# A change to a kernel

A Trainium2 kernel in raw Bass. Each change is traced through the code before it is run; then its result is given, and at the end why.

## The inputs

From the reference program:

~~~python
D_MODEL = 1024
BATCH = 1
SEQ = 256
DEPTH = 2
GRID_W = 64
CTX_LEN = 256
EPS = 1e-6
ROPE_BASE = 10000.0
MLA_HEADS = 8
MLA_Q_RANK = D_MODEL // 4
MLA_KV_RANK = D_MODEL // 8
MLA_NOPE = 64
MLA_ROPE = 32
MLA_V = 64
MLA_IN = MLA_Q_RANK + MLA_KV_RANK + MLA_ROPE
MLA_SCALE = (MLA_NOPE + MLA_ROPE) ** -0.5
Q_BLOCK = 128
CONV_DIM = D_MODEL // 2
CONV_WIDTH = 3
EVEN_IN = MLA_IN + 3 * CONV_DIM
EVEN_MIX = MLA_HEADS * MLA_V + CONV_DIM
ML_HEADS = 4
ML_DQK = D_MODEL // 8
ML_DV = D_MODEL // 4
ML_CHUNK = 64
ML_QKVG = ML_HEADS * (2 * ML_DQK + ML_DV) + 4 * ML_HEADS
ML_MIX = ML_HEADS * ML_DV
ODD_IN = ML_QKVG + ML_MIX
F_BIAS = 3.0
PEER_HEADS = 8
PEER_NKEYS = 128
PEER_N = PEER_NKEYS * PEER_NKEYS
PEER_DKEY = 256
PEER_DHALF = PEER_DKEY // 2
PEER_TOPK = 16
PEER_BLOCK = 128
HEAD_DIM = 64
N_HEADS_DIFF = 4
N_HEADS_FOX = 4
N_HEADS_SB = 4
N_HEADS_DSA = 4
N_IDX_HEADS = 8
IDX_DIM = 64
TOPK_MAX = 256
ROPE_THETA = 500000.0
ROPE_DIM = HEAD_DIM // 4
D_FF = 2816
N_BRANCH = 4
def setup_inputs(seed=0):
    out = dict(first_inputs(seed))
    for name, value in second_inputs(seed + 1).items():
        if name != "x":
            out[name + "_2"] = value
    return out
def setup_inputs(seed=0):
    import zlib
    import numpy as np
    out = dict(_drawn_inputs(seed))
    spreads = {}
    factors = {'norm2_g': 3.192,
     'mla_q_norm': 8.0,
     'mla_kv_norm': 8.0,
     'mlstm_head_g': 7.449,
     'ffn1_norm_2': 3.993,
     'mix_norm_2': 3.543,
     'lam_q1_2': 8.0,
     'lam_q2_2': 2.778,
     'lam_k2_2': 5.178,
     'diff_gain_2': 8.0,
     'b_gate_2': 22.113,
     'ffn2_norm_2': 4.916,
     'final_norm_2': 8.698}
    for name, (base, spread) in spreads.items():
        noise = np.random.default_rng([zlib.crc32(name.encode()), seed]).standard_normal(out[name].shape)
        drawn = base * np.exp(spread * noise) if base else spread * noise
        out[name] = __import__('jax').numpy.asarray(drawn.astype(out[name].dtype))
    for name, factor in factors.items():
        out[name] = (out[name] * factor).astype(out[name].dtype)
    return out
~~~

## The kernel

This version passes the check below. Parts that the changes do not touch are left out, as marked.

~~~python
import itertools
import math
from contextlib import ExitStack
import concourse.bass as bass
import numpy as np
from concourse import mybir
from concourse.alu_op_type import AluOpType as ALU
F32 = mybir.dt.float32
F32R = mybir.dt.float32r
I32 = mybir.dt.int32
U32 = mybir.dt.uint32
BF16 = mybir.dt.bfloat16
ACT = mybir.ActivationFunctionType
X = mybir.AxisListType.X
P = 128
D = 1024
KC = D // P
T = 256
TT = T // P
EPS = 1e-6
# ... lines 21 to 26 left out
PE_H, PE_K, PE_TOP = 8, 128, 16
# ... lines 28 to 48 left out
def buffer(ctx, nc, name, shape, dt=F32):
    return ctx.enter_context(nc.sbuf_tensor(Names.own(name), shape, dt))
class Chain:
    def __init__(self, engine, written):
        self.engine, self.written, self.count, self.start = engine, written, 0, 0
    def then(self, instruction):
        instruction.then_inc(self.written, 1)
        self.count = self.count + 1
        self.engine.wait_ge(self.written, self.start + self.count)
class Lazy:
    def __init__(self, engine, written):
        self.engine, self.written, self.count, self.seen = engine, written, 0, 0
# ... lines 61 to 67 left out
class Stage:
    last = []
    def __init__(self, nc):
        self.nc, self.memory, self.sems = nc, ExitStack(), []
    def __enter__(self):
        return self
    def sem(self, name):
        guard = self.nc.semaphore(Names.own(name))
        s = guard.__enter__()
        self.sems.append((guard, s))
        return s
    def sems_of(self, name, n):
        return [self.sem(f"{name}{i}") for i in range(n)]
    def sbuf(self, name, shape, dt=F32):
        return self.memory.enter_context(self.nc.sbuf_tensor(Names.own(name), shape, dt))
    def psum(self, name, shape):
        return self.memory.enter_context(self.nc.psum_tensor(Names.own(name), shape, F32))
    def begin(self):
        self.guard = self.nc.Block()
        block = self.guard.__enter__()
        old = list(Stage.last)
        @block.gpsimd
        def _(pool):
            for _, s in old:
                pool.sem_clear(s)
# ... lines 93 to 97 left out
        for guard, _ in Stage.last:
# ... lines 99 to 106 left out
    nc.tensor.matmul(halves, lhs[0], pair, start=start, stop=False, skip_group_check=True)
    return nc.tensor.matmul(halves[:, 0], lhs[1], pair[:, 0], start=False, stop=stop, skip_group_check=True)
def high_part(nc, high, src):
    return nc.scalar.activation(high, src, ACT.Copy)
def low_part(nc, low, src, high):
    return nc.vector.tensor_tensor(low, src, high.bitcast(F32), ALU.subtract)
class NormIn:
    def __init__(self, nc, st, ident, xs, tiles, spans, high, low, banks, hT=None, rows=None, tmp=None, halves=None):
        self.nc, self.ident, self.xs, self.tiles, self.spans = nc, ident, xs, tiles, spans
        self.high, self.low, self.banks, self.hT = high, low, banks, hT
# ... lines 117 to 123 stand in the diff
            self.tmp = tmp or st.sbuf("modulated", [P, 2, self.n * P])
        self.ss, self.mean, self.root, self.inv = (st.sbuf(x, [P, self.n]) for x in ("ss", "mean", "root", "inv"))
        (self.summed, self.meaned, self.rooted, self.own, self.scaled, self.turned, self.high_kept, self.split) = (
            st.sem(x) for x in ("rows_summed", "means_ready", "roots_ready", "norm_dve_wrote", "rows_scaled",
                                "rows_turned", "cols_high_kept", "cols_split"))
# ... lines 129 to 140 stand in the diff
        self.nc.gpsimd.tensor_tensor(self.inv[:, :], self.mean[:, :], self.root[:, :], ALU.pow).then_inc(self.rooted, 1)
# ... lines 142 to 160 stand in the diff
        for c in range(KC):
            if then and c >= 2:
                then(c - 2)
# ... lines 164 to 180 left out
        for part, scale, shift in self.spans:
# ... lines 182 to 191 left out
        for part, scale, shift in self.spans:
# ... lines 193 to 195 left out
    def dve_low(self, dve, c):
        nc = self.nc
        if self.shifted or self.hT is not None:
            if self.shifted:
                dve.wait_ge(self.high_kept, c + 1)
                nc.vector.tensor_copy(self.high[:, c, :], self.value(c)).then_inc(self.own, 1)
            else:
                self.dve_value(dve, c)
            dve.wait_ge(self.own, self.steps + 1 + c)
            nc.vector.tensor_tensor(self.low[:, c, :], self.value(c), self.high[:, c, :].bitcast(F32), ALU.subtract) \
                .then_inc(self.split, 1)
        else:
            dve.wait_ge(self.high_kept, c + 1)
            for part, scale, _ in self.spans:
                last = nc.vector.scalar_tensor_tensor(self.low[:, c, part], self.banks[c % len(self.banks)][:, part],
# ... lines 211 to 220 stand in the diff
            if k:
                act.wait_ge(self.squared, k)
# ... lines 223 to 230 stand in the diff
            return memory.enter_context(nc.sbuf_tensor(Names.own(name), shape, dt, side="right"))
        self.nc, self.loaded = nc, loaded
        self.parts = right("carried_parts", [P, KC, 2, T], F32R)
        self.raw = right("carried_raw", [P, 2, 2 * D])
        self.lead_high = right("lead_high", [P, D], F32R)
        self.lead_low = right("lead_low", [P, D], F32R)
class Loaded:
    def __init__(self, sems):
        self.sems, self.counts = sems, [0, 0]
class Entry:
    def __init__(self, nc, st, ident, xs, tiles):
        self.nc, self.ident, self.xs, self.tiles, self.n = nc, ident, xs, tiles, len(tiles)
        self.square = st.sbuf("square", [P, self.n, D])
        self.ss, self.mean, self.root, self.inv = (st.sbuf(x, [P, self.n]) for x in ("ss", "mean", "root", "inv"))
        self.ones = st.sbuf("ones", [P, P])
        self.diag = st.sbuf("inverse_diagonals", [P, self.n, P])
        self.inv_cols = st.sbuf("inverse_by_column", [P, self.n * P])
        self.summed, self.meaned, self.set, self.rooted, self.own, self.diag_ready, self.spread, self.kept = (
            st.sem(x) for x in ("rows_summed", "means_ready", "constants_set", "roots_ready", "entry_dve_wrote",
                                "diagonals_ready", "inverses_spread", "inverses_kept"))
# ... lines 251 to 253 left out
    def pool_root(self, pool):
        self.nc.gpsimd.memset(self.ones[:, :], 1.0).then_inc(self.set, 1)
        self.nc.gpsimd.memset(self.root[:, :], -0.5).then_inc(self.set, 1)
        pool.wait_ge(self.set, 2)
        pool.wait_ge(self.meaned, 1)
        self.nc.gpsimd.tensor_tensor(self.inv[:, :], self.mean[:, :], self.root[:, :], ALU.pow).then_inc(self.rooted, 1)
# ... lines 260 to 265 left out
        chain = Chain(dve, self.own)
# ... lines 267 to 285 left out
class HandOn:
    def __init__(self, nc, st, carry, ident, xs, tiles, banks, gain, lead):
        self.nc, self.carry, self.ident, self.xs, self.tiles = nc, carry, ident, xs, tiles
        self.banks, self.gain, self.lead = banks, gain, lead
        self.final, self.turned, self.high_kept, self.split, self.lead_ready, self.lead_split = (
            st.sem(x) for x in ("rows_final", "next_turned", "next_high_kept", "next_split", "lead_high_ready",
                                "lead_split"))
        loaded = carry.loaded
        loaded.counts = [n + 16 for n in loaded.counts]
        self.lead_loaded = loaded.counts[0]
# ... lines 296 to 324 left out
    def dve_low(self, dve, half):
        for c in range(half * KC // 2, (half + 1) * KC // 2):
            dve.wait_ge(self.high_kept, c + 1)
            self.nc.vector.scalar_tensor_tensor(self.carry.parts[:, c, 1, :], self.bank(c), self.gain[:, c:c + 1],
                                                self.carry.parts[:, c, 0, :].bitcast(F32), ALU.mult, ALU.subtract) \
                .then_inc(self.split, 1)
# ... lines 331 to 337 stand in the diff
        w_high = st.sbuf("w_high", [P, ring, D], F32R)
        w_low = st.sbuf("w_low", [P, ring, D], F32R)
        acc = [st.psum(f"acc{r}", [P, 512]) for r in range(accs)]
# ... lines 341 to 346 stand in the diff
        block = st.begin()
        s_high, s_low = h_parts
        scale_at = {3 + 2 * c: c for c in range(KC)}
        @block.sync
        def _(sp):
# ... lines 352 to 357 stand in the diff
        @block.tensor
        def _(pe):
            for b in range(nblocks):
# ... lines 361 to 363 left out
                high, low = (carry.lead_high, carry.lead_low) if b == 0 else (w_high[:, b % ring], w_low[:, b % ring])
# ... lines 365 to 421 left out
def gated_mlp(nc, ident, xs, tiles, up, nblocks, parts, down, carry, following, combine):
    W, UP = 512, 2 * parts
    NP = UP + 2
# ... lines 425 to 427 left out
        high = st.sbuf("pieces_high", [P, NP, W], F32R)
        low = st.sbuf("pieces_low", [P, NP, W], F32R)
        h_parts = carry.parts
# ... lines 431 to 438 left out
        carry.loaded.counts = [n + 16 * (nblocks // 2 - 1) for n in up_before]
        hand = HandOn(nc, st, carry, ident, xs, tiles, [psA[b][p] for b in range(2) for p in range(parts)],
                      *following) if following else None
        down_loaded = st.sems_of("down_loaded", 2)
        high_ready = st.sems_of("piece_high_ready", NP)
        split = st.sems_of("piece_split", NP)
        used = st.sems_of("piece_used", NP)
        activated, gated, gated_high, weighted, added, scaled, totals, done = (
            st.sem(x) for x in ("activated", "gated", "gated_high", "weighted", "hidden_added", "hidden_scaled",
                                "totals_ready", "sum_kept"))
        block = st.begin()
# ... lines 450 to 471 left out
        def _(pool):
            entry.pool_root(pool)
# ... lines 474 to 489 left out
            def add_last(j, s):
                pe.wait_ge(weighted, j + 3)
                for n in range(2):
                    p = UP + n
                    pe.wait_ge(split[p], j + 3)
                    for t in range(TT):
                        cut = slice(t * P, (t + 1) * P)
                        three_products(nc, psF[t][n][:, :], (g_high[:, s, cut], g_low[:, s, cut]),
                                       (high[:, p, :], low[:, p, :]), False, True).then_inc(totals, 1)
# ... lines 499 to 609 left out
    def __init__(self, nc, st, sources, raws, parts):
        self.nc, self.sources, self.raws, self.parts = nc, sources, raws, parts
        self.raw = st.sbuf("piece_raw", [P, raws, D])
        self.high = st.sbuf("piece_high", [P, parts, D], F32R)
        self.low = st.sbuf("piece_low", [P, parts, D], F32R)
        self.loaded = st.sems_of("piece_loaded", raws)
        self.high_ready, self.split, self.used = (st.sem(x) for x in ("piece_high_ready", "piece_split", "piece_used"))
        self.halves = 2 * len(sources)
# ... lines 618 to 624 left out
        b, cut = n // 2, slice(n % 2 * 512, (n % 2 + 1) * 512)
# ... lines 626 to 634 left out
        b, cut = n // 2, slice(n % 2 * 512, (n % 2 + 1) * 512)
# ... lines 636 to 640 left out
        b, cut = n // 2, slice(n % 2 * 512, (n % 2 + 1) * 512)
# ... lines 642 to 656 left out
        (c_loaded, b_loaded, rows_loaded, bias_loaded, silu_done, rows_stored, c_split, kept, cols_turned, own) = (
            st.sem(x) for x in ("c_loaded", "b_loaded", "c_rows_loaded", "bias_cols_loaded", "silu_done",
                                "silu_rows_stored", "c_split", "rows_kept", "cols_turned", "dve_wrote"))
        block = st.begin()
# ... lines 661 to 691 left out
        def _(act):
            act.wait_ge(c_loaded, 16)
            nc.scalar.activation(sc[:, :, :], cc[:, :, :], ACT.Silu).then_inc(silu_done, 1)
            act.wait_ge(silu_done, 1)
            high_part(nc, sc_high[:, :, :], sc[:, :, :]).then_inc(c_split, 1)
            act.wait_ge(rows_loaded, 16)
            nc.scalar.activation(plain_rows[:, :], plain_rows[:, :], ACT.Silu).then_inc(silu_done, 1)
            for n in range(pieces.halves):
                pieces.act_high(act, n)
# ... lines 701 to 730 left out
    tiles = [tile for g in groups for tile in g[0]]
    spans = [(slice(k * T, (k + 1) * T), g[1], g[2]) for k, g in enumerate(groups)]
    experts(nc, ident, consts, w_q, subkeys, u, v, xs, tiles, [g[3] for g in groups], spans, spilled, routed_dram,
            sparse_from, scattered_dram, following, halves)
class Arena:
    def __init__(self, stage, nc, name, size):
        self.nc, self.base, self.size = nc, nc.sbuf_base, size
        stage.sbuf(name, [P, size // 4])
    def at(self, offset, name, shape, dt=F32):
# ... lines 740 to 743 left out
        return self.nc.alloc_sbuf_tensor_at(Names.own(name), shape, dt, offset=self.base + offset)
def experts(nc, ident, consts, w_q, subkeys, u, v, xs, tiles, gate_rows, spans, spilled, routed_dram, sparse_from,
            scattered_dram=None, following=None, halves=None):
    H, K, V = PE_H, PE_TOP, 2
# ... lines 748 to 760 left out
    RR, RB, AHEAD, AR, AD = 3, 4, 3, 6, 4
# ... lines 762 to 803 left out
    with Stage(nc) as st:
        raw = st.sbuf("w_raw", [P, RR, D])
        high = st.sbuf("w_high", [P, RB, D], F32R)
        low = st.sbuf("w_low", [P, RB, D], F32R)
# ... lines 808 to 825 left out
        S = arena.at(8 * KB, "scores", [P, HP, TT, V, PE_K])
# ... lines 827 to 829 left out
        same = arena.at(24 * KB, "same", [P, V, U, K, K], BF16)
# ... lines 831 to 835 left out
        G = arena.at(0, "routing_chunk", [P, 2, NC, JC, GT])
# ... lines 837 to 873 left out
        squares = RowSquares(nc, st, xs, halves,
                             [(tiles[t], 0) for t in range(ND)]
                             + ([(tiles[GATHERED], i) for i in range(2)] if items else [])
                             + [(tiles[t], 1) for t in range(ND)])
# ... lines 878 to 894 left out
        block = st.begin()
# ... lines 896 to 972 left out
        def _(pool):
# ... lines 974 to 985 left out
            for h in range(H if SCATTERED is not None else 0):
# ... lines 987 to 990 left out
                for k in range(h * K, (h + 1) * K):
                    pool.indirect_dma_start(scattered_dram.rearrange("j i t -> (j i t)").unsqueeze(1),
# ... lines 993 to 998 stand in the diff
                pe.wait_ge(normed.split, c + 1)
# ... lines 1000 to 1450 left out
    def __init__(self, nc, st, modulate, jobs, ring, silu, junk):
        self.nc, self.m, self.jobs, self.ring, self.silu, self.junk = nc, modulate, jobs, ring, silu, junk
        self.work = [(m, g, v) for m, (g, vs) in enumerate(jobs) for v in vs]
        self.upto = [sum(len(vs) for _, vs in jobs[:m + 1]) for m in range(len(jobs))]
        self.n = len(self.work)
        self.silu_loaded, self.multiplied, self.own = (
            st.sem(x) for x in ("silu_rows_loaded", "columns_multiplied", "columns_finished"))
        self.loaded = st.sems_of("mod_w_loaded", ring.shape[1])
        self.finished = 0
# ... lines 1460 to 1466 left out
        sp.dma_start(self.ring[:, m % r, :], self.m["tiles"][self.jobs[m][0] - 2 * KC]).then_inc(self.loaded[m % r], 16)
# ... lines 1468 to 1502 left out
def even_mixer(nc, ident, consts, cols, norm, modulate, w, xs, halves):
    N, H, A, B = 2 * T, MLA_H, MLA_QD, MLA_N
# ... lines 1505 to 1513 left out
    both = (0, 1)
# ... lines 1515 to 1528 left out
    with Stage(nc) as st:
# ... lines 1530 to 1561 left out
        ring = st.sbuf("mod_w", [P, 3, D])
        silu = st.sbuf("silu_rows", [P, 2, D])
        junk = second.at(16 * KB, "products", [P, D])
        ss, mean, root, inv = (st.sbuf(x, [P, 2, 4]) for x in ("low_ss", "low_mean", "low_root", "low_inv"))
        half = st.sbuf("minus_half", [P, 2, 4])
# ... lines 1567 to 1572 left out
        squares = RowSquares(nc, st, xs, halves, [(t, i) for i in range(2) for t in range(4)])
# ... lines 1574 to 1587 left out
        block = st.begin()
# ... lines 1589 to 1637 left out
        def _(pool):
            normed.pool_root(pool)
            nc.gpsimd.memset(half[:, :, :], -0.5).then_inc(halved, 1)
            pool.wait_ge(halved, 1)
            pool.wait_ge(meaned, 1)
            nc.gpsimd.tensor_tensor(inv[:, :, :], mean[:, :, :], half[:, :, :], ALU.pow).then_inc(powered, 1)
# ... lines 1644 to 1649 stand in the diff
                w_high, w_low = pieces.pe_half(pe, n)
                if n < KR:
# ... lines 1652 to 1656 left out
                elif n < OUT:
                    j = (n - CONV) // 2
                    to = bank[3] if n < CONV else conv_bank(j)
# ... lines 1660 to 1887 left out
        def _(dve):
# ... lines 1889 to 1971 left out
            def add_rows(i):
                part = slice(i * 512, (i + 1) * 512)
                for t in range(4):
# ... lines 1975 to 1979 left out
                                                        gates[:, 1 if t < 2 else 0, part], ALU.mult))
# ... lines 1981 to 1987 stand in the diff
                normed.dve_low(dve, c)
# ... lines 1989 to 2026 left out
def mlstm(nc, ident, consts, cols, norm, modulate, w, xs, halves):
    N, H, DV = 2 * T, ML_H, ML_DV
    scale = ML_DQK ** -0.5
    AHEAD = 4
    KB = 1024
# ... lines 2032 to 2044 left out
    with Stage(nc) as st:
# ... lines 2046 to 2056 left out
        W = first.at(8 * KB, "weights", [P, 2, 2, 4, T])
# ... lines 2058 to 2072 left out
        gate = st.sbuf("gate_row", [P, D])
# ... lines 2074 to 2143 left out
        def _(pool):
# ... lines 2145 to 2147 left out
            pool.wait_ge(halved, 1)
            for h in range(H):
# ... lines 2150 to 2156 left out
                            .then_inc(decay_masked, 1)
# ... lines 2158 to 2163 stand in the diff
                w_high, w_low = pieces.pe_half(pe, n)
                if n < V:
                    m = n // 2
                    to = acc[3] if m == 0 else acc[(m - 1) % 4]
# ... lines 2168 to 2562 left out
ROTATED, BLOCKS = 17, 25
# ... lines 2564 to 2567 left out
class RopeAngles:
    STEPS = 12
    TURN = 2.0 * math.pi
    def __init__(self, nc, st, following):
        self.nc, self.f = nc, following
        self.pos = st.sbuf("positions", [P, T], I32)
        self.fr = st.sbuf("freqs", [P, 2])
        self.ang = st.sbuf("angle", [P, 2, T])
        self.turns = st.sbuf("turns", [P, 2, T])
        self.whole = st.sbuf("whole_turns", [P, 2, T], I32)
        self.landed = st.sems_of("following_landed", len(following["loads"]))
        self.pos_loaded, self.freq_loaded, self.reduced, self.sines, self.own = (
            st.sem(x) for x in ("pos_loaded", "freq_loaded", "reduced", "sines", "angles_wrote"))
# ... lines 2581 to 2592 left out
    def dve_step(self, dve, k):
# ... lines 2594 to 2624 left out
        else:
            dve.wait_ge(self.sines, 2)
# ... lines 2627 to 2633 stand in the diff
    VB = NV * KC * VAL_WIDTH // G
    BLOCKS_IN = VB + NB * KC
    group_end = [KC * VAL_WIDTH // 512 * (g + 1) - 1 for g in range(NV)] \
# ... lines 2637 to 2645 left out
    with Stage(nc) as st:
# ... lines 2647 to 2674 left out
        SS, PB = 3, 3
# ... lines 2676 to 2750 left out
        def out_bank(o):
# ... lines 2752 to 2773 stand in the diff
                    for r, stores in enumerate((2, 1, 1)):
                        sp.wait_ge(gate_stored[r], 16 * stores)
                    following.sp_load(sp, gates_dram)
                d = b - VB - 6
                if d >= 0:
                    sp.wait_ge(group_kept, NV + d + 1)
                    sp.dma_start(gates_dram[d], gate[:, d % GR, :]).then_inc(gate_stored[d % GR], 16)
            for r in range(GR):
                sp.wait_ge(gate_stored[r], 16 * len(range(r, NB * KC, GR)))
            sp.wait_ge(following.later_loaded, 16)
# ... lines 2784 to 2916 left out
        def _(act):
# ... lines 2918 to 2928 stand in the diff
                    nc.scalar.activation(vals[:, :, g * VAL_WIDTH:(g + 1) * VAL_WIDTH],
# ... lines 2930 to 3019 left out
        def _(dve):
            chain = Lazy(dve, own)
            def make_low(n):
# ... lines 3023 to 3029 stand in the diff
                chain.wrote(nc.vector.tensor_tensor(lprod[:, :, :], pairs[:, :, 0, :], pairs[:, :, 1, :], ALU.mult))
                chain.settle()
                nc.vector.tensor_scalar(diff_gain[:, :], cols[:, COLS[f"diff_{l}"]], 1.0 - LAM_INIT[l], None, ALU.mult)
# ... lines 3033 to 3256 left out
    def __init__(self, nc, memory, xs, used_gain, branch_w):
        spare = xs[:, 0:2, :].rearrange("p a d -> p (a d)")
        self.nc, self.w, self.raw0 = nc, branch_w, spare[:, 0:self.WIDTH]
        self.raw1 = buffer(memory, nc, "branch_raw_1", [P, self.WIDTH])[:, :]
        self.high, self.low = [buffer(memory, nc, x, [P, self.LED], F32R) for x in ("branch_high_0", "branch_low_0")]
        self.last_gate = used_gain[:, 0:T]
        self.gates = [spare[:, self.WIDTH + b * T:self.WIDTH + (b + 1) * T] for b in range(3)] + [self.last_gate]
        self.three = spare[:, self.WIDTH:self.WIDTH + 3 * T]
# ... lines 3265 to 3285 left out
def merge_out(nc, ident, xs, tiles, branch_w, w_out, gates_dram, yT, first, carry, gain, lead):
    NB, Y, RING, MR = 4, 10, 2, 3
    chunks = [(0, 4), (4, 6), (6, 8), (8, 10)]
    LED = FirstBranch.LED
    with Stage(nc) as st:
# ... lines 3291 to 3314 left out
        def raw_of(n):
            return (first.raw0, first.raw1)[n] if n < 2 else raw[:, n % RING, :]
# ... lines 3317 to 3336 left out
        def _(pe):
# ... lines 3338 to 3370 left out
            for half in range(2):
# ... lines 3372 to 3378 stand in the diff
                    .then_inc(paired, 1)
                pool.wait_ge(paired, n + 1)
                if n >= RING:
                    pool.wait_ge(m_split, n - RING + 1)
                nc.gpsimd.tensor_tensor(merged[:, s, :], prod[:, s, 0, :], prod[:, s, 1, :], ALU.add).then_inc(summed, 1)
        @block.scalar
        def _(act):
            def branch_high(n):
                if n >= 2:
                    act.wait_ge(w_loaded[n % RING], 16 * (n // RING))
# ... lines 3389 to 3423 left out
        def _(dve):
# ... lines 3425 to 3428 left out
            def merged_low(c):
                dve.wait_ge(m_high_ready, c + 1)
                low_part(nc, m_low[:, c % MR, :], merged[:, c % RING, :], m_high[:, c % MR, :]).then_inc(m_split, 1)
            def weigh(n):
                if n >= 1:
                    dve.wait_ge(opened, n)
                if n >= RING:
                    dve.wait_ge(summed, n - RING + 1)
                for b in range(NB):
                    dve.wait_ge(used, NB * n + b + 1)
# ... lines 3439 to 3444 stand in the diff
            def add(i, k):
                dve.wait_ge(totals, i * nt + k + 1)
                rows = xs[:, tiles[k], i * 512:(i + 1) * 512]
                nc.vector.tensor_tensor(rows, acc[i][k][:, :], rows, ALU.add).then_inc(hand.final, 1)
            for c in range(Y):
                dve.wait_ge(y_high_ready, c + 1)
                low_part(nc, y_low[:, c, :], yT[:, c, :], y_high[:, c, :]).then_inc(y_split, 1)
                if c == 3:
                    branch_low(0)
            for n in range(KC):
                if n + 1 < KC:
# ... lines 3456 to 3463 stand in the diff
                for k in range(nt):
# ... lines 3465 to 3468 left out
def hybrid_branches(nc, ident, consts, cols, w, l, xs, cos, sin, yT, gates_dram, carry, carried, following):
    with ExitStack() as ctx:
        hT = buffer(ctx, nc, "hT", [P, KC, T])
        h_parts = [buffer(ctx, nc, x, [P, KC, T], F32R) for x in ("hT_high", "hT_low")]
        qk = buffer(ctx, nc, "qk", [P, BLOCKS, T])
# ... lines 3474 to 3483 stand in the diff
    def swiglu(n, l, carry, following):
# ... lines 3485 to 3487 left out
    def into_mlp(n, l):
        return gain(f"ffn{n}_{l}"), [w[f"up{n}"][l][s] for s in range(2)]
    def into_qk(l):
# ... lines 3491 to 3497 stand in the diff
            yT = buffer(outer, nc, "branchesT", [P, 10, T])
            first = FirstBranch(nc, outer, xs, norm_f, w["branch"][l])
            hybrid_branches(nc, ident, consts, cols, w, l, xs, cos, sin, yT, gates_dram[l], carry, carried, first)
            carried = ExitStack()
            carry = Carry(nc, carried, loaded)
            merge_out(nc, ident, xs, (2, 3), w["branch"][l], w["out"][l], gates_dram[l], yT, first, carry,
# ... lines 3504 to 3510 stand in the diff
        square = st.sbuf("square", [P, n, D])
        ss, mean, root, inv = (st.sbuf(x, [P, n]) for x in ("ss", "mean", "root", "inv"))
        summed, meaned, halved, rooted, own, scaled = (
            st.sem(x) for x in ("summed", "meaned", "exponents_set", "rooted", "dve_wrote", "rows_scaled"))
        stored = st.sems_of("rows_stored", n)
        if hand:
            carry, ident, next_gain, lead = hand
# ... lines 3518 to 3522 left out
            def _(sp):
                for k, t in enumerate(tiles):
                    sp.wait_ge(scaled, k + 1)
                    sp.dma_start(out[k * P:(k + 1) * P, :], xs[:, t, :]).then_inc(stored[k], 16)
                for s in stored:
                    sp.wait_ge(s, 16)
        if hand:
            @block.sync
            def _(sp):
                for slot in range(2):
                    hand.sp_lead(sp, slot)
            @block.tensor
            def _(pe):
                for half in range(2):
# ... lines 3537 to 3574 stand in the diff
                for half in range(2):
                    hand.dve_low(dve, half)
                hand.dve_done(dve)
            else:
                dve.wait_ge(scaled, n)
def build(nc, a, out):
# ... lines 3581 to 3585 left out
    routed = [nc.dram_tensor(f"routing_dram_{l}", [PE_K // 8, P, n // 16, 8 * 16], F32, kind="Internal").ap()
              for l, n in enumerate((2 * T - P, T - P))]
    gates_dram = [nc.dram_tensor(f"gate_logits_dram_{l}", [4 * KC, P, T], F32, kind="Internal").ap() for l in range(2)]
# ... lines 3589 to 3595 stand in the diff
                 (xs[:, 2:4, :], a["x"].rearrange("(t p) d -> p t d", p=P)),
                 (iota[:, :], a["iota"]), (cols[:, :], a["vectors"])]
        consts = dict(iota=iota[:, :], iota16=iota[:, 0:PE_TOP], sel4=a["sel4"], token=a["token"], mla_rope=a["mla_rope"], mla_swap=a["mla_swap"])
# ... lines 3599 to 3603 left out
        first["gathered"] = [ctx.enter_context(nc.semaphore(f"rows_gathered{r}")) for r in range(GATHER_RING)]
# ... lines 3605 to 3617 left out
        loaded = Loaded([ctx.enter_context(nc.semaphore(f"carried_raw_loaded{r}")) for r in range(2)])
# ... lines 3619 to 3738 left out
~~~

## The check

Each version is built for the chip and then run in the instruction-level simulator with its race detector on. The run must end, and the outputs must be finite and agree with the reference within bounds. A version can fail by a data race, a semaphore race, a deadlock, NaN or inf, wrong values, a read of memory that it has not written, or a refusal by the build. The simulator fills memory that was never written with NaN and refuses most reads of bytes that still belong to an earlier tile.

## Change 1, to the kernel above

~~~diff
--- before.py
+++ after.py
@@ -117,7 +117,7 @@
         self.n = len(tiles)
         self.rows = rows or st.sbuf("normed_rows", [P, self.n, D])
         self.diag = self.rows[:, 0, 0:self.n * P].rearrange("p (k t) -> p k t", k=self.n)
-        self.halves, self.steps = halves, 5 if halves is not None else 4
+        self.state, self.steps = halves, 0 if halves is not None else 4
         self.shifted = any(shift is not None for _, _, shift in spans)
         self.moved = hT is None and self.shifted
         if self.moved:
@@ -129,12 +129,14 @@
         self.halved = st.sem("exponents_set")
     def act_squares(self, act):
         nc = self.nc
-        if self.halves is not None:
+        if self.state is not None:
             return
         for k, t in enumerate(self.tiles):
             nc.scalar.activation(self.rows[:, k, :], self.xs[:, t, :], ACT.Square, accum_out=self.ss[:, k:k + 1]) \
                 .then_inc(self.summed, 1)
     def pool_root(self, pool):
+        if self.state is not None:
+            return
         self.nc.gpsimd.memset(self.root[:, :], -0.5).then_inc(self.halved, 1)
         pool.wait_ge(self.halved, 1)
         pool.wait_ge(self.meaned, 1)
@@ -142,19 +144,18 @@
     def dve_scale(self, dve):
         nc = self.nc
         chain = Chain(dve, self.own)
-        if self.halves is not None:
-            part = self.halves[:, self.tiles[0]:self.tiles[-1] + 1, :]
-            chain.then(nc.vector.tensor_tensor(self.ss[:, :], part[:, :, 0], part[:, :, 1], ALU.add))
-        else:
+        if self.state is None:
             dve.wait_ge(self.summed, self.n)
-        nc.vector.tensor_scalar(self.mean[:, :], self.ss[:, :], 1.0 / D, EPS, ALU.mult, ALU.add).then_inc(self.meaned, 1)
-        dve.wait_ge(self.rooted, 1)
-        chain.then(nc.vector.tensor_tensor(self.root[:, :], self.inv[:, :], self.inv[:, :], ALU.mult))
-        chain.then(nc.vector.tensor_tensor(self.root[:, :], self.root[:, :], self.mean[:, :], ALU.mult))
-        chain.then(nc.vector.tensor_scalar(self.root[:, :], self.root[:, :], -0.5, 1.5, ALU.mult, ALU.add))
-        chain.then(nc.vector.tensor_tensor(self.inv[:, :], self.inv[:, :], self.root[:, :], ALU.mult))
+            nc.vector.tensor_scalar(self.mean[:, :], self.ss[:, :], 1.0 / D, EPS, ALU.mult, ALU.add) \
+                .then_inc(self.meaned, 1)
+            dve.wait_ge(self.rooted, 1)
+            chain.then(nc.vector.tensor_tensor(self.root[:, :], self.inv[:, :], self.inv[:, :], ALU.mult))
+            chain.then(nc.vector.tensor_tensor(self.root[:, :], self.root[:, :], self.mean[:, :], ALU.mult))
+            chain.then(nc.vector.tensor_scalar(self.root[:, :], self.root[:, :], -0.5, 1.5, ALU.mult, ALU.add))
+            chain.then(nc.vector.tensor_tensor(self.inv[:, :], self.inv[:, :], self.root[:, :], ALU.mult))
         for k, t in enumerate(self.tiles):
-            nc.vector.tensor_scalar(self.diag[:, k, :], self.ident[:, :], self.inv[:, k:k + 1], None, ALU.mult) \
+            inv = self.inv[:, k:k + 1] if self.state is None else self.state.inverse[:, t:t + 1]
+            nc.vector.tensor_scalar(self.diag[:, k, :], self.ident[:, :], inv, None, ALU.mult) \
                 .then_inc(self.scaled, 1)
     def pe_turn(self, pe, then=None):
         nb = len(self.banks)
@@ -211,10 +212,17 @@
                                                       scale[:, c:c + 1], self.high[:, c, part].bitcast(F32),
                                                       ALU.mult, ALU.subtract)
             last.then_inc(self.split, 1)
+class RowState:
+    def __init__(self, at):
+        self.squares = at[:, 0:8].rearrange("p (t i) -> p t i", i=2)
+        self.sums, self.means, self.roots, self.inverse = (at[:, n:n + 4] for n in (12, 24, 36, 48))
 class RowSquares:
-    def __init__(self, nc, st, xs, halves, order):
-        self.nc, self.xs, self.halves, self.order = nc, xs, halves, order
-        self.final, self.squared = st.sem("rows_final"), st.sem("rows_squared")
+    def __init__(self, nc, st, xs, state, order):
+        self.nc, self.xs, self.state, self.order = nc, xs, state, order
+        self.halves = state.squares
+        self.final, self.squared, self.meaned, self.set, self.rooted, self.own = (
+            st.sem(x) for x in ("rows_final", "rows_squared", "row_means_ready", "row_exponents_set", "row_roots_ready",
+                                "row_roots_wrote"))
     def act_squares(self, act, scratch):
         for k, (t, i) in enumerate(self.order):
             act.wait_ge(self.final, k + 1)
@@ -223,8 +231,23 @@
             self.nc.scalar.activation(scratch(t, i), self.xs[:, t, i * 512:(i + 1) * 512], ACT.Square,
                                       accum_out=self.halves[:, t, i:i + 1]).then_inc(self.squared, 1)
         act.wait_ge(self.squared, len(self.order))
+    def pool_root(self, pool):
+        at = self.state
+        self.nc.gpsimd.memset(at.roots, -0.5).then_inc(self.set, 1)
+        pool.wait_ge(self.set, 1)
+        pool.wait_ge(self.meaned, 1)
+        self.nc.gpsimd.tensor_tensor(at.inverse, at.means, at.roots, ALU.pow).then_inc(self.rooted, 1)
     def dve_done(self, dve):
+        nc, at, chain = self.nc, self.state, Chain(dve, self.own)
         dve.wait_ge(self.final, len(self.order))
+        dve.wait_ge(self.squared, len(self.order))
+        chain.then(nc.vector.tensor_tensor(at.sums, at.squares[:, :, 0], at.squares[:, :, 1], ALU.add))
+        nc.vector.tensor_scalar(at.means, at.sums, 1.0 / D, EPS, ALU.mult, ALU.add).then_inc(self.meaned, 1)
+        dve.wait_ge(self.rooted, 1)
+        chain.then(nc.vector.tensor_tensor(at.roots, at.inverse, at.inverse, ALU.mult))
+        chain.then(nc.vector.tensor_tensor(at.roots, at.roots, at.means, ALU.mult))
+        chain.then(nc.vector.tensor_scalar(at.roots, at.roots, -0.5, 1.5, ALU.mult, ALU.add))
+        chain.then(nc.vector.tensor_tensor(at.inverse, at.inverse, at.roots, ALU.mult))
 class Carry:
     def __init__(self, nc, memory, loaded):
         def right(name, shape, dt=F32):
@@ -331,7 +354,7 @@
     def dve_done(self, dve):
         dve.wait_ge(self.split, KC)
         dve.wait_ge(self.lead_split, 2)
-def project_qk(nc, ident, xs, tiles, w, nblocks, carry, dst, hT, h_parts):
+def project_qk(nc, ident, xs, tiles, w, nblocks, carry, dst, hT, h_parts, later):
     ring, ahead, accs = 4, 2, 5
     with Stage(nc) as st:
         wt = carry.raw[:, :, :].rearrange("p s (b n) -> p (s b) n", b=2)
@@ -341,6 +364,7 @@
         spread_bank = st.psum("inverse_spread", [P, 512])
         entry = Entry(nc, st, ident, xs, tiles)
         loaded = st.sems_of("weights_loaded", ring)
+        later_loaded = st.sems_of("chain_weights_loaded", len(later))
         high_ready, split, product, kept, joined, scaled, high_kept, parts_split = (
             st.sem(x) for x in ("weights_high_ready", "weights_split", "product_ready", "product_kept", "cols_joined",
                                 "cols_scaled", "cols_high_kept", "cols_split"))
@@ -352,6 +376,11 @@
             for b in range(ring, nblocks):
                 sp.wait_ge(split, b - ring + 1)
                 sp.dma_start(wt[:, b % ring], w[b]).then_inc(loaded[b % ring], 16)
+                if b == 2 * ring:
+                    for (to, frm), s in zip(later, later_loaded):
+                        sp.dma_start(to, frm).then_inc(s, 16)
+            for s in later_loaded:
+                sp.wait_ge(s, 16)
         @block.gpsimd
         def _(pool):
             entry.pool_root(pool)
@@ -993,6 +1022,7 @@
                                             bass.IndirectOffsetOnAxis(ap=cell_at[:, k:k + 1], axis=0),
                                             sel[:, SCATTERED, 2, k:k + 1], None, compute_op=ALU.add) \
                         .then_inc(scattered[h % 2], 16)
+            squares.pool_root(pool)
         @block.tensor
         def _(pe):
             def turn_back(c):
@@ -1644,6 +1674,7 @@
             pool.wait_ge(rotated, 1)
             nc.gpsimd.tensor_copy(kT[ROPE, :, :], k_raw[ROPE, :].unsqueeze(1).broadcast_to([A - B, H, N])) \
                 .then_inc(k_spread, 1)
+            squares.pool_root(pool)
         @block.tensor
         def _(pe):
             def project(n):
@@ -1981,7 +2012,10 @@
                     chain.settle()
                     nc.vector.tensor_tensor(xs[:, t, part], xs[:, t, part], v[:, t, :], ALU.add) \
                         .then_inc(squares.final, 1)
-                dve.wait_ge(squares.final, 4 * i + 4)
+                if i == 0:
+                    dve.wait_ge(squares.final, 4)
+                else:
+                    squares.dve_done(dve)
             normed.dve_scale(dve)
             pieces.dve_low(dve, 0)
             for c in range(KC // 2):
@@ -2158,6 +2192,7 @@
                 if h >= 1:
                     head_power(pool, h - 1)
             head_power(pool, H - 1)
+            squares.pool_root(pool)
         @block.tensor
         def _(pe):
             def project(n):
@@ -2627,7 +2662,13 @@
             vector.tensor_scalar(self.f["sin"], self.f["sin"], fr[:, 1:2], None, ALU.mult).then_inc(self.own, 1)
             dve.wait_ge(self.own, self.STEPS - 1)
 VAL_WIDTH = 256
-def mixer_chain(nc, ident, consts, cols, w, l, hT, h_parts, cos, sin, qk, vals, sticks, ya, yT, gates_dram, following):
+def chain_weights(w, l, b):
+    blocks = VALS // VAL_WIDTH * KC * VAL_WIDTH // D
+    if b < blocks:
+        return w["vals"][l][b]
+    d = b - blocks
+    return w["gate"][l][d // 4, :, d % 4 * D:(d % 4 + 1) * D]
+def mixer_chain(nc, ident, consts, cols, w, l, hT, h_parts, cos, sin, qk, vals, sticks, ya, yT, gates_dram, following, led):
     H, NB, G = 4, 4, KC * P
     RR, RB, AHEAD, LEAD, GR = 3, 3, 4, 5, 3
     NV = VALS // VAL_WIDTH
@@ -2752,22 +2793,22 @@
             u = units[o]
             dv = u["v"][0].shape[1]
             return ps[5][u["at"]:u["at"] + dv, 0:P] if u["form"] == "cols" else ps[5][:, 0:dv]
+        def raw_of(b):
+            return led[b] if b < len(led) else raw[:, b % RR, :]
+        def loads_of(b):
+            return len(range(b % RR, b + 1, RR)) - (b % RR < len(led))
         def weights(b):
-            if b < VB:
-                return w["vals"][l][b]
-            d = b - VB
-            return w["gate"][l][d // NB, :, d % NB * G:(d % NB + 1) * G]
+            return chain_weights(w, l, b)
         @block.sync
         def _(sp):
-            sp.dma_start(raw[:, 0, :], weights(0)).then_inc(w_loaded[0], 16)
             sp.dma_start(wf[:, :, :], w["forget"][l]).then_inc(landed[0], 16)
             sp.dma_start(wi[:, :, :], w["index"][l]).then_inc(landed[1], 16)
             sp.dma_start(b_fgt[:, :], w["b_forget"][l]).then_inc(landed[2], 16)
             sp.dma_start(lv[:, :], w["lambdas"][l].partition_broadcast(P)).then_inc(landed[3], 16)
             sp.dma_start(pick[:, :], consts["sel4"]).then_inc(landed[4], 16)
-            for b in range(1, BLOCKS_IN + 6):
+            for b in range(len(led), BLOCKS_IN + 6):
                 if b < BLOCKS_IN:
-                    if b >= RR:
+                    if b >= RR + len(led):
                         sp.wait_ge(split, 2 * (b - RR + 1))
                     sp.dma_start(raw[:, b % RR, :], weights(b)).then_inc(w_loaded[b % RR], 16)
                 if b == BLOCKS_IN:
@@ -2918,11 +2959,11 @@
             def make_high(n):
                 b, half = n // 2, n % 2
                 cut = slice(half * 512, (half + 1) * 512)
-                if half == 0:
-                    act.wait_ge(w_loaded[b % RR], 16 * (b // RR + 1))
+                if half == 0 and b >= len(led):
+                    act.wait_ge(w_loaded[b % RR], 16 * loads_of(b))
                 if b >= RB:
                     act.wait_ge(used, n - 2 * RB + 1)
-                high_part(nc, high[:, b % RB, cut], raw[:, b % RR, cut]).then_inc(high_ready, 1)
+                high_part(nc, high[:, b % RB, cut], raw_of(b)[:, cut]).then_inc(high_ready, 1)
             def keep_group(g):
                 act.wait_ge(used, group_end[g] + 1)
                 if g < NV:
@@ -3023,7 +3064,7 @@
                 b, half = n // 2, n % 2
                 cut = slice(half * 512, (half + 1) * 512)
                 dve.wait_ge(high_ready, n + 1)
-                low_part(nc, low[:, b % RB, cut], raw[:, b % RR, cut], high[:, b % RB, cut]).then_inc(split, 1)
+                low_part(nc, low[:, b % RB, cut], raw_of(b)[:, cut], high[:, b % RB, cut]).then_inc(split, 1)
             def lambdas():
                 dve.wait_ge(landed[3], 16)
                 pairs = lv[:, :].rearrange("p (a b d) -> p a b d", a=2, b=2)
@@ -3372,7 +3413,7 @@
                 hand.pe_turn(pe, half)
         @block.gpsimd
         def _(pool):
-            for n in range(KC):
+            for n in range(KC - 1):
                 s = n % RING
                 pool.wait_ge(gated, NB * (n + 1))
                 nc.gpsimd.tensor_tensor(prod[:, s, 0:2, :], prod[:, s, 0:2, :], prod[:, s, 2:4, :], ALU.add) \
@@ -3439,6 +3480,14 @@
                     nc.vector.tensor_tensor(prod[:, n % RING, b, :], psb[b][:, 0:T],
                                             first.gates[b] if n == 0 else g[:, n % RING, b, :], ALU.mult) \
                         .then_inc(gated, 1)
+            def add_last():
+                s = (KC - 1) % RING
+                dve.wait_ge(gated, NB * KC)
+                nc.vector.tensor_tensor(prod[:, s, 0:2, :], prod[:, s, 0:2, :], prod[:, s, 2:4, :], ALU.add) \
+                    .then_inc(paired, 1)
+                dve.wait_ge(paired, KC)
+                dve.wait_ge(m_split, KC - RING)
+                nc.vector.tensor_tensor(merged[:, s, :], prod[:, s, 0, :], prod[:, s, 1, :], ALU.add).then_inc(summed, 1)
             def out_low(c):
                 dve.wait_ge(o_high_ready, c + 1)
                 low_part(nc, o_low[:, c % RING, :], o_raw[:, c % RING, :], o_high[:, c % RING, :]).then_inc(o_split, 1)
@@ -3456,8 +3505,13 @@
                     branch_low(n + 1)
                 if n >= 1:
                     merged_low(n - 1)
+                if n == KC - 1:
+                    out_low(n)
                 weigh(n)
-                out_low(n)
+                if n == KC - 1:
+                    add_last()
+                else:
+                    out_low(n)
             merged_low(KC - 1)
             hand.dve_lead(dve)
             for i in range(2):
@@ -3474,10 +3528,12 @@
         vals = buffer(ctx, nc, "vals", [P, TT, VALS])
         sticks = buffer(ctx, nc, "stick_probs", [P, 4, KEYS])
         ya = buffer(ctx, nc, "diff_out", [P, TT, 4 * P])
-        project_qk(nc, ident, xs, (2, 3), w["qk"][l], BLOCKS, carry, qk, hT, h_parts)
+        led = [xs[:, b, :] for b in range(2)]
+        project_qk(nc, ident, xs, (2, 3), w["qk"][l], BLOCKS, carry, qk, hT, h_parts,
+                   [(to, chain_weights(w, l, b)) for b, to in enumerate(led)])
         carried.close()
         mixer_chain(nc, ident, consts, cols, w, l, hT, h_parts, cos, sin, qk, vals, sticks, ya, yT, gates_dram,
-                    following)
+                    following, led)
 def second_block(nc, ident, consts, cols, w, xs, cos, sin, gates_dram, norm_f, loaded, halves):
     def gain(name):
         return cols[:, COLS[name]]
@@ -3491,7 +3547,7 @@
         return gain(f"mix_{l}"), [w["qk"][l][2 * s:2 * s + 2].rearrange("b p n -> p b n") for s in range(2)]
     carried = ExitStack()
     carry = Carry(nc, carried, loaded)
-    block_norm(nc, xs, norm_f, halves=halves, hand=(carry, ident, *into_mlp(1, 0)))
+    block_norm(nc, xs, norm_f, state=halves, hand=(carry, ident, *into_mlp(1, 0)))
     for l in range(2):
         swiglu(1, l, carry, into_qk(l))
         with ExitStack() as outer:
@@ -3504,7 +3560,7 @@
                       *into_mlp(2, l))
         swiglu(2, l, carry, into_mlp(1, 1) if l == 0 else None)
     carried.close()
-def block_norm(nc, xs, gain, out=None, halves=None, hand=None):
+def block_norm(nc, xs, gain, out=None, state=None, hand=None):
     tiles = (2, 3)
     n = len(tiles)
     with Stage(nc) as st:
@@ -3537,38 +3593,37 @@
                     hand.pe_turn(pe, half)
         @block.scalar
         def _(act):
-            for k, t in enumerate(tiles if halves is None else ()):
+            for k, t in enumerate(tiles if state is None else ()):
                 nc.scalar.activation(square[:, k, :], xs[:, t, :], ACT.Square, accum_out=ss[:, k:k + 1]) \
                     .then_inc(summed, 1)
             if hand:
                 hand.act_lead(act)
                 for half in range(2):
                     hand.act_high(act, half)
-        @block.gpsimd
-        def _(pool):
-            nc.gpsimd.memset(root[:, :], -0.5).then_inc(halved, 1)
-            pool.wait_ge(halved, 1)
-            pool.wait_ge(meaned, 1)
-            nc.gpsimd.tensor_tensor(inv[:, :], mean[:, :], root[:, :], ALU.pow).then_inc(rooted, 1)
+        if state is None:
+            @block.gpsimd
+            def _(pool):
+                nc.gpsimd.memset(root[:, :], -0.5).then_inc(halved, 1)
+                pool.wait_ge(halved, 1)
+                pool.wait_ge(meaned, 1)
+                nc.gpsimd.tensor_tensor(inv[:, :], mean[:, :], root[:, :], ALU.pow).then_inc(rooted, 1)
         @block.vector
         def _(dve):
             chain = Chain(dve, own)
-            if halves is None:
+            if state is None:
                 dve.wait_ge(summed, n)
-            else:
-                chain.then(nc.vector.tensor_tensor(ss[:, :], halves[:, tiles[0]:tiles[-1] + 1, 0],
-                                                   halves[:, tiles[0]:tiles[-1] + 1, 1], ALU.add))
-            nc.vector.tensor_scalar(mean[:, :], ss[:, :], 1.0 / D, EPS, ALU.mult, ALU.add).then_inc(meaned, 1)
-            dve.wait_ge(rooted, 1)
-            chain.then(nc.vector.tensor_tensor(root[:, :], inv[:, :], inv[:, :], ALU.mult))
-            chain.then(nc.vector.tensor_tensor(root[:, :], root[:, :], mean[:, :], ALU.mult))
-            chain.then(nc.vector.tensor_scalar(root[:, :], root[:, :], -0.5, 1.5, ALU.mult, ALU.add))
-            chain.then(nc.vector.tensor_tensor(inv[:, :], inv[:, :], root[:, :], ALU.mult))
+                nc.vector.tensor_scalar(mean[:, :], ss[:, :], 1.0 / D, EPS, ALU.mult, ALU.add).then_inc(meaned, 1)
+                dve.wait_ge(rooted, 1)
+                chain.then(nc.vector.tensor_tensor(root[:, :], inv[:, :], inv[:, :], ALU.mult))
+                chain.then(nc.vector.tensor_tensor(root[:, :], root[:, :], mean[:, :], ALU.mult))
+                chain.then(nc.vector.tensor_scalar(root[:, :], root[:, :], -0.5, 1.5, ALU.mult, ALU.add))
+                chain.then(nc.vector.tensor_tensor(inv[:, :], inv[:, :], root[:, :], ALU.mult))
+            inverse = inv if state is None else state.inverse[:, tiles[0]:tiles[-1] + 1]
             width = D // 2 if hand else D
             for h in range(D // width):
                 part = slice(h * width, (h + 1) * width)
                 for k, t in enumerate(tiles):
-                    nc.vector.scalar_tensor_tensor(xs[:, t, part], xs[:, t, part], inv[:, k:k + 1], gain[:, part], ALU.mult,
+                    nc.vector.scalar_tensor_tensor(xs[:, t, part], xs[:, t, part], inverse[:, k:k + 1], gain[:, part], ALU.mult,
                                                    ALU.mult).then_inc(hand.final if hand else scaled, 1)
             if hand:
                 hand.dve_lead(dve)
@@ -3589,7 +3644,7 @@
     with ExitStack() as ctx:
         xs = buffer(ctx, nc, "residual_rows", [P, 4, D])
         ident = buffer(ctx, nc, "ident", [P, P])
-        halves = buffer(ctx, nc, "row_squares", [P, 4, 2])
+        halves = RowState(buffer(ctx, nc, "row_state", [P, 64]))
         iota = buffer(ctx, nc, "iota", [P, P])
         cols = buffer(ctx, nc, "vectors", [P, NCOLS])
         loads = [(ident[:, :], a["ident"]), (xs[:, 0:2, :], a["ctx"].rearrange("(t p) d -> p t d", p=P)),
~~~

### Trace

1. Hunks in order.
- `NormIn`: `halves` becomes `state`; `steps` 5 → 0; with a state, the squares, Pool power and Newton steps are skipped and `diag` reads `state.inverse[:, t]`.
- New `RowState` over one `[P, 64]` buffer: `squares` columns 0-7, `sums` 12-15, `means` 24-27, `roots` 36-39, `inverse` 48-51.
- `RowSquares`: semaphores `meaned`, `set`, `rooted`, `own`; new `pool_root`; `dve_done` computes the inverse for all four tiles.
- `project_qk`: two DMAs into `xs[:, 0]`, `xs[:, 1]` at `b == 8`, semaphores `later_loaded`.
- `experts`, `even_mixer`, `mlstm`: `squares.pool_root(pool)` appended to Pool; in `even_mixer` `add_rows(1)` calls `dve_done`.
- `mixer_chain`: blocks 0, 1 come from `led`; `raw_of`, `loads_of`, changed `split` and `w_loaded` waits.
- `merge_out`: Pool runs n = 0..6; VectorE does n = 7 in `add_last` on `gated`, `paired`, `m_split`, `summed`.
- `block_norm`: uses `state.inverse`; `build` makes `RowState`.

2. `NormIn` counts. With a state no `chain.then` runs, so `own` is 0 after `dve_scale`, and `dve_low` waits `self.steps + 1 + c` = 1 at c = 0, 8 at c = 7. That matches one `own` increment per c. `diag` aliases `rows[:, 0]`; with a state no Square writes `rows`, so nothing conflicts. `state.inverse` comes from the previous stage, where the last `chain.then` waits `own` = 5.

3. `RowSquares` ordering. ScalarE writes `squares`, each with `then_inc(self.squared, 1)`; VectorE reads after `dve.wait_ge(self.squared, len(self.order))`. `sums` → `means` is a chain wait. Pool: memset `roots`, wait `set`, wait `meaned`, pow, `rooted`. VectorE overwrites `roots` only after `rooted`. In `even_mixer`, does Pool's memset of `roots` meet an earlier read? `NormIn` reads only `inverse`, and Pool's write of `inverse` follows `meaned`, far after `diag` was consumed if `dve_scale` there reads it at all. Operands are SBUF fp32, legal for Pool. Whether `mlstm` and `experts` call `dve_done` lies in lines left out; the method existed with one wait and `add_rows` formerly waited inline, which fits those two calling it.

4. Are all eight `squares` columns written before the add over four tiles? `even_mixer` orders `(t, i)` for t in 0..3, i in 0..1: all eight. Later stages with fewer tiles (the second `experts` handles T rows) rewrite only some columns; the others hold finite values from earlier stages, beginning with `even_mixer`, the first `RowSquares` user printed. Stale tiles give finite sums, `mean ≥ EPS`, a finite power, and `block_norm` reads only `inverse[:, 2:4]`. No unwritten byte is read; columns 8-11 and other gaps are never touched.

5. Deadlock through `pool_root` at the end of Pool's queue? `meaned` needs `final` and `squared`, which need earlier Pool work only; that work sits ahead in the queue. Any VectorE work after `dve_done` waits on `rooted`, which Pool reaches once its earlier items finish. A cycle would need an earlier Pool item waiting on VectorE work placed after `dve_done`; the printed Pool lines (`rotated`, `meaned`, head powers, scatters) belong to phases before the final rows.

6. `led` loads into `xs[:, 0:2]`. In the second block the tiles are (2, 3); `FirstBranch` already treats `xs[:, 0:2]` as `spare`. `project_qk` reads tiles 2, 3 through `Entry`. SP waits both `later_loaded` to 16 before the stage ends, so `mixer_chain` reads landed data. `b == 2 * ring` = 8 lies in `range(4, 25)`. `chain_weights`: `blocks` equals VB, since `G = KC * P = D`; `d // 4`, `d % 4 * D` match `NB` = 4.

7. Does `following` overwrite `spare` while `led` is read? `following.sp_load` is issued at `b == BLOCKS_IN`, after SP passed `split ≥ 2 * (BLOCKS_IN - 1 - RR + 1)`, well above 4. `split` ≥ 4 covers `make_low` n = 0..3, each behind `high_ready`, so both readers of `led` are done. Other loads of `FirstBranch` are left out; `later_loaded` is waited at the end of the same SP stream.

8. Ring in `mixer_chain`, RR = 3. b = 2 → slot 2, b = 3 → slot 0, b = 4 → slot 1, all first uses, no wait. b = 5 → slot 2 waits `split ≥ 6`: n = 0..5, block 2 done. b = 6 → slot 0 waits 8: block 3. `loads_of`: b = 2: len(range(2,3,3)) = 1, minus 0 → 16. b = 3: range(0,4,3) = 2, minus 1 → 16. b = 4: 2 − 1 → 16. b = 5: 2 − 0 → 32. b = 6: 3 − 1 → 32. Each matches the DMA count, and each next DMA on a slot is issued only after the previous was waited and split, so one is in flight per semaphore.

9. `merge_out`, KC = 8, RING = 2, s = 1. `paired`: Pool increments at n = 0..6 and waits `n + 1`, last 7. VectorE makes the eighth after `gated ≥ 32`. Can Pool's wait for 7 be met by 6 plus VectorE's increment? `weigh(7)` waits only `summed ≥ 6`, so that line does not cover Pool's n = 6. But `merged_low(6)` runs before `weigh(7)` in the same trip and waits `m_high_ready ≥ 7`. ScalarE's high part of `merged` for c = 6 must follow Pool's write; that wait on `summed` is left out, but the passing code reads Pool's output there. So `summed` = 7, and with it Pool's wait on `paired` = 7, precedes `add_last`.

10. `summed`: ScalarE's wait for 7 precedes `m_high_ready` = 7, hence VectorE's eighth increment; the wait for 8 needs all. `weigh(7)`'s wait for 6 is on VectorE before it. `paired ≥ 8` orders VectorE's in-place add before its read. `merged[:, 1]` was last read by `merged_low(5)`: `m_split ≥ 6` closes it, and ScalarE's read by `m_high_ready ≥ 6`. `prod[:, 1]` was last read by Pool n = 5: `summed ≥ 6`.

11. `out_low(7)` moved before `weigh(7)`: it waits `o_high_ready ≥ 8`. Slot 1 needs TensorE's use of c = 5, which needs `merged_low(5)`, done at n = 6. If ScalarE placed its out-high for 7 after work depending on `weigh(7)` it would hang; ScalarE's order is left out. `o_split` keeps its order 1..8.

12. `block_norm` with a state: the removed Pool block takes `halved`, `meaned`, `rooted`, and VectorE no longer waits on them. `inverse[:, k]` is tile 2 + k.

13. No printed line fails. Remaining risk, ranked: the second incrementing engine on `paired` and `summed`, closed by `dve.wait_ge(m_high_ready, c + 1)` in `merged_low(6)`; the moved `out_low(7)` against unseen ScalarE order; the stale columns of `squares`, closed by the full order in `even_mixer`. The forecast is a pass.

Verdict before the run: it passes the check (chance of passing: 70 in 100).

### Result

The version failed with a data race.

~~~text
RaceCondition: Serialization hazard (Pool instruction with Q7 core 0 writing SBUF partitions 64-79 then Pool instruction with Q7 core 4 writing SBUF partitions 64-79): the earlier instruction is Pool instruction #10 and engine Pool is only synchronized with Pool instructions through #9 when the current instruction issues; two Q7 cores both reading, or both writing, the same 16 SBUF partitions at the same time can corrupt data and hang the Pool engine (seen on trn2 hardware). Make the Pool engine wait for the earlier instruction's completion before it issues the current one.
Earlier instruction:
I-630 :  PL TensorCopy wait:S[rotated]>=1 out=[dt.float32@mla_kT_443_set+262144:[[4096, 32], [1, 4096]]] in=[dt.float32@k_rope_432_set+32768:[[512, 32], [0, 8], [1, 512]]]  update:S[k_rope_spread]++1
Current instruction:
I-631 :  PL Memset out=[dt.float32@row_state_set+36:[[64, 128], [1, 4]]] mode=Const constant=3204448256  update:S[row_exponents_set]++1
~~~

## Trying a fix

The earlier instruction is the `tensor_copy` into `kT[ROPE, :, :]`: offset 262144 over a row of 4096 is partition 64, with 32 partitions. Q7 cores count from that start, so core 0 writes partitions 64-79. The current one is the memset of `at.roots`: column 36, rows of 64, all 128 partitions from 0, so core 4 owns 64-79. Change 1 appended `squares.pool_root(pool)` directly behind the copy, and its first wait, on `set`, follows the memset. Pool queue order does not hold core 4 back until core 0 finishes. Pool must wait for the copy's own completion, `k_spread`, before the memset. That belongs at this call, because `pool_root` is shared. In `mlstm` and `experts` the preceding operands are left out; their partitions likely start at 0, and no printed line shows the slip there.

~~~diff
--- before.py
+++ after.py
@@ -1675,4 +1675,5 @@
             nc.gpsimd.tensor_copy(kT[ROPE, :, :], k_raw[ROPE, :].unsqueeze(1).broadcast_to([A - B, H, N])) \
                 .then_inc(k_spread, 1)
+            pool.wait_ge(k_spread, 1)
             squares.pool_root(pool)
         @block.tensor
~~~

The wait at 1 is met only by the copy's completion if, as is likely, `k_spread` has no other increment, so both the memset and the later power start after core 0 has finished. The copy depends only on `rotated`, which change 1 leaves alone, so no cycle arises. No memory is added. The main risk is a second fault hidden behind this one: the Pool calls in `mlstm` or `experts`, or the changed `merge_out` and `mixer_chain` counts. Chance of passing: 80 in 100.

The patched version passed the check.

The run confirms that Pool's wait on `k_spread` cures the fault, and the whole change now passes; the patched version was not run on a chip. The patch gives up only the overlap of the 4-column memset with the copy and keeps every part of the change. That `k_spread` has no other increment and that the operands in `mlstm` start at partition 0 were guesses at left-out lines. For `experts` the try is wrong to call the preceding operands left out: the hunk prints an indirect DMA in front of `squares.pool_root(pool)`, with `cell_at[:, k:k + 1]` and `sel[:, SCATTERED, 2, k:k + 1]`. The Pool instructions before that loop, which come directly in front when `SCATTERED` is `None`, are left out. No hunk was tested alone.

## Why change 1 failed

The rule that decides the case comes from the message: two Q7 cores must not both write, or both read, the same 16 partitions at once, even in different tensors. The Trainium skill ("GPSIMD Engine Reference") states that consecutive Pool instructions are no barrier between cores. Before the change the copy was the last instruction of that Pool block, so nothing followed it there. The message reports corruption and hangs seen on trn2, so a chip is at risk; no chip run is shown.

The trace in hindsight. Step 3 went wrong: "In `even_mixer`, does Pool's memset of `roots` meet an earlier read?" It tested only other accesses to the same bytes and assumed that two Pool instructions on different tensors need no order. Step 5 looked at "`pool_root` at the end of Pool's queue" for deadlock alone. No step examined the instruction in front of the memset. Step 13's "No printed line fails" is therefore false: the appended `squares.pool_root(pool)` in `even_mixer` is a printed line.

The hunk prints what was needed to see it: a copy to the slice `kT[ROPE, :, :]` of `A - B` partitions, with `.then_inc(k_spread, 1)` and no Pool wait on `k_spread` before the memset. The definition of `ROPE` is left out, but a slice so named and sized called for a check of its start partition.

Step 3's doubt "if `dve_scale` there reads it at all" stayed open and does not bear on this failure. Step 4 is wrong to call `even_mixer` "the first `RowSquares` user printed": `experts` is printed before it, and the order in which `build` calls them is left out. That does not bear on this failure either. The counts of steps 2, 8, 9 and 10 hold. The three risks ranked in step 13 stand unchanged in the patched version, which passed.

To carry over. When a compute instruction is added to a Pool stream, count the Q7 cores of it and of each earlier Pool compute instruction that Pool has not yet waited for, each from the start partition of its operand. Where different cores would both write, or both read, the same 16 partitions, even in different tensors, Pool must wait for the earlier instruction's completion first. Where the same core serves those partitions in both, this rule asks for no wait.
